# A change to a kernel

A Trainium2 kernel in raw Bass. Each change is traced through the code before it is run; then its result is given, and at the end why.

## The inputs

From the reference program:

~~~python
D_MODEL = 1024
BATCH = 1
SEQ = 256
DEPTH = 1
DEC_BATCH = 1
DEC_SEQ = 1024
PAST_LEN = 512
GRID_W = 64
HEAD_DIM = 128
N_HEADS = D_MODEL // HEAD_DIM
N_KV_HEADS = N_HEADS // 4
Q_BLOCK = 128
ROPE_THETA = 10000.0
ATTN_W = N_HEADS * HEAD_DIM
KV_W = N_KV_HEADS * HEAD_DIM
POOL_WINDOWS = (2, 4, 8, 16)
POOL_GROUPS = len(POOL_WINDOWS)
POOL_W = D_MODEL // 2
POOL_GC = POOL_W // POOL_GROUPS
IN_W = ATTN_W + 2 * KV_W + POOL_W + 2 * D_MODEL
N_EXP_GROUPS = 4
EXP_PER_GROUP = 4
N_EXPERTS = N_EXP_GROUPS * EXP_PER_GROUP
TOP_K = 2
D_EXPERT = 256
EPS = 1e-6
kernel_name = "hybrid_diffusion_prefix_gqa_pool_hiermoe_step"
_drawn_inputs = setup_inputs
def setup_inputs(seed: int = 0) -> dict:
    key = jax.random.key(seed)
    ks = jax.random.split(key, 26)
    f32 = jnp.float32
    nrm = lambda k, shape, s: jax.random.normal(k, shape, f32) * s
    return {
        'x_prompt': nrm(ks[0], (BATCH, SEQ, D_MODEL), 1.0),
        'x_sample': nrm(ks[1], (DEC_BATCH, DEC_SEQ, D_MODEL), 1.0),
        'cache_k': nrm(ks[2], (DEC_BATCH, DEPTH, PAST_LEN, N_KV_HEADS, HEAD_DIM), 1.0),
        'cache_v': nrm(ks[3], (DEC_BATCH, DEPTH, PAST_LEN, N_KV_HEADS, HEAD_DIM), 1.0),
        'c': nrm(ks[4], (DEC_BATCH, D_MODEL), 1.0),
        'c_ctx': nrm(ks[5], (D_MODEL,), 1.0),
        'norm1_g': 1.0 + nrm(ks[6], (DEPTH, D_MODEL), 0.02),
        'norm2_g': 1.0 + nrm(ks[7], (DEPTH, D_MODEL), 0.02),
        'w_ada': nrm(ks[8], (DEPTH, D_MODEL, 6 * D_MODEL), 0.5 * D_MODEL ** -0.5),
        'b_ada': nrm(ks[9], (DEPTH, 6 * D_MODEL), 0.02),
        'w_in': nrm(ks[10], (DEPTH, D_MODEL, IN_W), D_MODEL ** -0.5),
        'q_norm_g': 1.0 + nrm(ks[11], (DEPTH, HEAD_DIM), 0.02),
        'k_norm_g': 1.0 + nrm(ks[12], (DEPTH, HEAD_DIM), 0.02),
        'w_pool': nrm(ks[13], (DEPTH, POOL_GROUPS, POOL_GC, POOL_GC), POOL_GC ** -0.5),
        'pool_scale': 1.0 + nrm(ks[14], (DEPTH, POOL_W), 0.02),
        'w_branch_a': nrm(ks[15], (DEPTH, ATTN_W, D_MODEL), ATTN_W ** -0.5),
        'w_branch_b': nrm(ks[16], (DEPTH, POOL_W, D_MODEL), POOL_W ** -0.5),
        'w_out': nrm(ks[17], (DEPTH, D_MODEL, D_MODEL), D_MODEL ** -0.5),
        'w_router_group': nrm(ks[18], (DEPTH, D_MODEL, N_EXP_GROUPS), D_MODEL ** -0.5),
        'w_router_expert': nrm(ks[19], (DEPTH, D_MODEL, N_EXPERTS), D_MODEL ** -0.5),
        'w_exp_gate': nrm(ks[20], (DEPTH, N_EXPERTS, D_MODEL, D_EXPERT), D_MODEL ** -0.5),
        'w_exp_up': nrm(ks[21], (DEPTH, N_EXPERTS, D_MODEL, D_EXPERT), D_MODEL ** -0.5),
        'w_exp_down': nrm(ks[22], (DEPTH, N_EXPERTS, D_EXPERT, D_MODEL), D_EXPERT ** -0.5),
        'final_norm_g': 1.0 + nrm(ks[23], (D_MODEL,), 0.02),
    }
def setup_inputs(seed=0):
    import zlib
    import numpy as np
    out = dict(_drawn_inputs(seed))
    spreads = {}
    factors = {'cache_k': 8.0,
     'cache_v': 8.0,
     'norm1_g': 2.887,
     'norm2_g': 5.567,
     'q_norm_g': 8.0,
     'k_norm_g': 3.092,
     'pool_scale': 8.0,
     'final_norm_g': 2.902}
    for name, (base, spread) in spreads.items():
        noise = np.random.default_rng([zlib.crc32(name.encode()), seed]).standard_normal(out[name].shape)
        drawn = base * np.exp(spread * noise) if base else spread * noise
        out[name] = __import__('jax').numpy.asarray(drawn.astype(out[name].dtype))
    for name, factor in factors.items():
        out[name] = (out[name] * factor).astype(out[name].dtype)
    return out
~~~

## The kernel

This version passes the check below. Parts that the changes do not touch are left out, as marked.

~~~python
from collections import namedtuple
from contextlib import ExitStack
import numpy as np
import concourse.bass as bass
from concourse import mybir
ALU = mybir.AluOpType
ACT = mybir.ActivationFunctionType
AX = mybir.AxisListType
F32 = mybir.dt.float32
F32R = mybir.dt.float32r
I32 = mybir.dt.int32
P = 128
D = 1024
CTX, LAT, PAST = 256, 1024, 512
TOK = CTX + LAT
TILES = TOK // P
CTX_TILES = CTX // P
# ... lines 18 to 23 left out
EG, EPG, NE, FE = 4, 4, 16, 256
NR = EG + NE
EPS = 1e-6
GRID_W, THETA = 64, 10000.0
# ... lines 28 to 36 left out
HOME, T = 2, 108
FILLS = -(-TOK // T)
HOMES = HOME * NE
WHOLE = float(3 << 22)
SPARE = max(min(k * -(-(TOK - HOME * T) // T), (2 * TOK - (HOME * T - T + 1) * k) // T) for k in range(1, NE + 1))
SLOTS = HOMES + SPARE
# ... lines 43 to 46 left out
    def step(self, ins):
        ins.then_inc(self.sem, 1)
        self.n += 1
        self.eng.wait_ge(self.sem, self.extra + self.n)
# ... lines 51 to 55 left out
def build(nc, io, last_block=99):
    with ExitStack() as ctx:
        base = (nc.sbuf_base + 31) // 32 * 32
        def at(name, shape, dt, off):
            return nc.alloc_sbuf_tensor_at(name, shape, dt, offset=base + off)
# ... lines 61 to 65 left out
        KB = 1024
        RA, RHL, RKV, RW, RS, RC = 0, 40 * KB, 120 * KB, 176 * KB, 200 * KB, 205 * KB
        psum = ctx.enter_context(nc.psum_tensor("psum", [P, 4096], F32))
# ... lines 69 to 86 left out
        rstd = small("rstd", [P, TILES])
# ... lines 88 to 172 left out
        with nc.Block() as block:
# ... lines 174 to 258 left out
            def _(pe):
# ... lines 260 to 356 left out
                def spread(n, j):
                    pe.wait_ge(s["rt_r"], j + 1)
                    pe.wait_ge(s["rs_out"], 2 * j)
                    for t in range(TILES):
                        a = par_sets[j] + TOK + t * P if t < CTX_TILES else AUX[0] + (t - CTX_TILES) * P
                        mm = pe.transpose(psum[:, a:a + P], rt[:, t:t + 1].broadcast_to([P, P]), ident[:])
                    mm.then_inc(s["rs_mm"], 1)
# ... lines 364 to 861 left out
        before_r = at("before_r", [P, P], F32R, RS + 1280)
        ones_r = at("ones_r", [P, P], F32R, RS + 1792)
        shift_logit = at("shift_logit", [P, 2, NR], F32, RS + 2304)
        logits = at("logits", [P, TILES, NR], F32, RS + 2560)
# ... lines 866 to 907 left out
        def over_units(eng, prologue, step, epilogue, own=None, per=0, merge_weights=lambda: None):
# ... lines 909 to 929 left out
        def split_rows(kv, g):
            return slice(None), slice(CTX_TILES + 3 * g, CTX_TILES + 3 * g + 3), slice(kv * HD, (kv + 1) * HD)
        r_at = [RKV + 32 * KB]
# ... lines 933 to 961 stand in the diff
        w_hi_top = routed("w_hi_top", [P, 2 * TILES], F32R)
        w_lo_top = routed("w_lo_top", [P, 2 * TILES])
        id_sum = routed("id_sum", [P, HOMES])
# ... lines 965 to 970 left out
        ids = kept("ids", [P, SLOTS], I32)
# ... lines 972 to 976 left out
        chosen = kept("chosen", [P, 2, TILES, NE], F32)
        ranks = kept("ranks", [P, TILES, NE], F32)
# ... lines 979 to 981 left out
        tabs = {}
# ... lines 983 to 1022 left out
        def over_experts(eng, step, own=None, per=0):
# ... lines 1024 to 1034 left out
        def later(e, n):
# ... lines 1036 to 1042 stand in the diff
            with eng.If(n > 0):
# ... lines 1044 to 1053 left out
        with nc.Block() as block:
            @block.sync
            def _(sp):
# ... lines 1057 to 1142 left out
                sp.dma_start(route[:], io["route"]).then_inc(s["m_consts"], 16)
# ... lines 1144 to 1161 left out
                def step(e, q):
                    if more(e, 2):
                        load_gu(e + 2, q, 0)
                        load_gu(e + 2, q, 1)
                    if later(e, 1) and more(e, 1):
                        load_dn(e + 1, 1 - q)
                sp.wait_ge(s["r_rows"], 4)
                for q in range(2):
                    sp.dma_start(dn_raw[q][:], w_dn[q:q + 1].rearrange("o p k n -> p (o k) n")).then_inc(s[f"e_dn_in{q}"], 16)
                over_experts(sp, step)
                sp.wait_ge(s["e_gu"], 2 * NE)
# ... lines 1173 to 1183 left out
            def _(pool):
                def split(x, w=None):
# ... lines 1186 to 1198 left out
                    nc.gpsimd.tensor_tensor(q_lo[x.par][:], q, q_hi[x.par][:], ALU.subtract).then_inc(s["a_q_lo_r"], 1)
                def step(w, x, n, second=False):
                    if n is not None:
                        split(n, w)
# ... lines 1203 to 1209 left out
                for j in range(2):
                    pool.wait_ge(s["r_rows"], j + 1)
# ... lines 1212 to 1227 left out
                def step(e, q):
                    if more(e, 2):
                        load_x(e + 2, 0)
                        load_x(e + 2, 1)
                    if later(e, 1):
                        add_y(e - 1, 0)
                        add_y(e - 1, 1)
                pool.wait_ge(s["a_fill"], 16 * (TILES + 2))
                pool.wait_ge(s["r_rows"], 3)
                load_x(1, 0)
                load_x(1, 1)
                over_experts(pool, step, own, 4)
                add_y(NE - 1, 0)
# ... lines 1241 to 1243 left out
                own = Tally(pool, s["o_pool_c"])
                def body():
                    pool.wait_ge(s["e_down"], 2 * NE)
                    nc.gpsimd.dma_start(route[:], io["route"]).then_inc(s["o_in"], 16)
                    pool.wait_ge(s["r_rows"], 5)
                    with pool.Fori(0, SPARE) as i:
                        own.enter(i, 3)
                        pass_wait(pool)
                        own.step(nc.gpsimd.tensor_copy(x_row[0][0:T, :], ids[0:T, bass.ds(i + HOMES, 1)]))
# ... lines 1253 to 1266 left out
                pool.sem_inc(s["f_all"], 1)
            @block.tensor
            def _(pe):
# ... lines 1270 to 1291 left out
                def values(x, c):
                    b, g = c % 3, c // 3
                    m, last = uses(x, g), c == x.keys // P - 1
# ... lines 1295 to 1331 left out
                def step(w, x, n, second=False):
                    for g in range(GRP):
                        block_(w, g)
                        if g < GRP - 1:
                            head(x, g + 1)
                    if n is not None:
                        head(n, 0)
                    tail(w)
# ... lines 1340 to 1359 left out
                pe.transpose(psum[0:2 * KC, LG + P:LG + 2 * P], m2[:].rearrange("p c q -> p (c q)"), ident[:]).then_inc(s["m_rows_ps"], 1)
# ... lines 1361 to 1379 left out
                def turn(t):
# ... lines 1381 to 1383 left out
                        mm = pe.transpose(psum[:, TURN + k * P:TURN + (k + 1) * P], x1[:, t, k * P:(k + 1) * P], ident[:])
# ... lines 1385 to 1390 stand in the diff
                                       start=(k == 0), stop=(k == KC - 1))
                    mm.then_inc(s["m_logit"], 1)
                def shift():
                    pe.wait_ge(s["m_wr"], 16)
                    for q in range(2):
                        for k in range(KC):
# ... lines 1397 to 1402 stand in the diff
                    if t == 1:
                        pe.wait_ge(s["m_last"], len(GROUPS))
                    elif t >= 2:
                        pe.wait_ge(s["m_o_gated"], t - 1)
                    if t:
                        pe.wait_ge(s["m_mh"], t + 2)
                    else:
                        pe.wait_ge(s["m_mh"], 1)
# ... lines 1411 to 1416 stand in the diff
# ... lines 1417 to 1429 left out
                    if t == 1:
# ... lines 1431 to 1458 stand in the diff
                    if at_start(e, 1):
                        if e:
                            pe.wait_ge(s["e_x_lo"], r + 1)
                    else:
                        pe.wait_ge(s["e_x_lo"], 2 * e + r)
                    dst = turned_at(Y_PS if at_start(e, r) else XT_PS)
                    for k in range(KC):
                        mm = pe.transpose(dst[:, k // 4, k % 4, :], xg[r][0:T, k * P:(k + 1) * P], ident[0:T, 0:T])
                    mm.then_inc(s["e_turned"], 1)
                def gate_up(e, q, c):
                    pe.wait_ge(s["e_gu_hi"], 2 * e + c + 1)
                    pe.wait_ge(s["e_x_hi"], 2 * e + 2)
                    pe.wait_ge(s["e_x_lo"], 2 * e + 2)
                    if later(e, 1):
                        pe.wait_ge(s["e_gu_s"], 2 * e + c - 1)
                    elif c == 0:
                        pe.wait_ge(s["r_rows"], 3)
                    else:
                        pe.wait_ge(s["r_rows"], 4)
                    for h in range(2):
                        for k in range(KC):
                            pe.matmul(psum[:, GU_PS[c][h]:GU_PS[c][h] + 4 * T], gu_hi[q][:, c, k, h * P:(h + 1) * P], xT[q][:, k, :], start=(k == 0), stop=False)
                    pe.wait_ge(s["e_gu_lo"], 2 * e + c + 1)
# ... lines 1482 to 1502 left out
                def step(e, q):
                    if later(e, 2) and more(e, 1):
                        turn(e + 1, 0)
                    gate_up(e, q, 0)
                    if not later(e, 2):
                        turn(e + 1, 0)
                    if later(e, 1):
                        down(e - 1, 1 - q, 0)
                    if more(e, 1):
                        turn(e + 1, 1)
                    gate_up(e, q, 1)
                    if later(e, 1):
                        down(e - 1, 1 - q, 1)
# ... lines 1516 to 1530 stand in the diff
                    mm.then_inc(s["r_ids_ps"], 1)
                    with pe.Fori(0, SPARE) as i:
# ... lines 1533 to 1572 left out
            def _(act):
# ... lines 1574 to 1585 left out
                def row(x):
# ... lines 1587 to 1592 left out
                def step(w, x, n, second=False):
                    for g in range(GRP):
                        high(w, 3 * g + 1)
                        high(w, 3 * g + 2)
                        if g < GRP - 1:
                            high(w, 3 * g + 3)
                            head(x, g + 1)
                        if second:
                            v_high(1, g)
                    row(w)
                    if n is not None:
                        head(n, 0)
                    high(x, 0)
# ... lines 1606 to 1667 left out
                act.wait_ge(s["m_consts"], 16)
                nc.scalar.copy(before_r[:], tabs["before"]).then_inc(s["m_casts"], 1)
                nc.scalar.copy(ones_r[:], ones[:].broadcast_to([P, P])).then_inc(s["m_casts"], 1)
                for t in range(TILES):
# ... lines 1672 to 1677 left out
                    nc.scalar.activation(rstd[:, t:t + 1], ssq[:, t:t + 1], ACT.Sqrt, bias=eps[:], scale=1.0 / D).then_inc(s["m_rt"], 1)
                    act.wait_ge(s["m_turned"], t + 1)
                    act.wait_ge(s["m_logit"], t)
                    nc.scalar.copy(x1T[:].rearrange("p k n -> p (k n)"), psum[:, TURN:TURN + D]).then_inc(s["m_x1T"], 1)
                act.wait_ge(s["m_mmO"], TILES)
# ... lines 1683 to 1691 stand in the diff
                    if later(e, 2):
# ... lines 1693 to 1722 left out
                def step(e, q):
                    if later(e, 1) and more(e, 1):
                        x_high(e + 1, 1 - q, 0)
                    if more(e, 1):
                        gu_high(e + 1, 1 - q, 0)
                    from_low(e, 0)
                    if not later(e, 1):
                        x_high(1, 1, 0)
                        x_high(1, 1, 1)
                    sigmoid(e, 0)
                    hidden_high(e, q, 0)
                    if later(e, 1):
                        y_out(e - 1, 0)
                        if more(e, 1):
                            x_high(e + 1, 1 - q, 1)
                    if more(e, 1):
                        gu_high(e + 1, 1 - q, 1)
                    dn_high(e, q)
                    from_low(e, 1)
                    sigmoid(e, 1)
                    hidden_high(e, q, 1)
                    if later(e, 1):
                        y_out(e - 1, 1)
# ... lines 1746 to 1774 left out
            def _(dve):
# ... lines 1776 to 1806 left out
                def step(w, x, n, second=False):
                    for g in range(GRP):
                        low(w, 3 * g + 1)
                        if g < GRP - 1:
                            head(x, g + 1)
                        elif n is not None:
                            head(n, 0)
                        low(w, 3 * g + 2)
                        if g < GRP - 1:
                            low(w, 3 * g + 3)
                        if second:
                            v_low(1, g)
                    inverse_sums(x)
                    out(w)
                    low(x, 0)
# ... lines 1822 to 1851 left out
                tt, ts = nc.vector.tensor_tensor, nc.vector.tensor_scalar
# ... lines 1853 to 1906 left out
                for q in range(2):
                    tt(w_scaled[:, q, :, :], w_route[:], m2[:, :, q:q + 1].broadcast_to([P, KC, NR]), ALU.mult).then_inc(s["m_w_scaled"], 1)
                rows = "p k n -> p (k n)"
                def add_out(t):
# ... lines 1911 to 1916 left out
                    dve.sem_inc(s["m_o_gated"], 1)
# ... lines 1918 to 1928 left out
                def modulate(t):
                    q = int(t >= CTX_TILES)
                    dve.wait_ge(row_in["m2", q], ROW_IN["m2"])
# ... lines 1932 to 1937 stand in the diff
                        low(t + 2, t + 4)
                    if t == 2:
                        dve.wait_ge(s["m_cst_ps"], 1)
# ... lines 1941 to 1998 stand in the diff
                dve.wait_ge(s["r_e_w"], 1)
                own.step(ts(v1[:], wexp[:], 1.0, None, ALU.add))
                own.step(nc.vector.reciprocal(v1[:], v1[:]))
                own.step(tt(w_top[:, 0, :], v1[:], psel[:], ALU.mult))
                own.step(tt(w_top[:, 1, :], w_top[:, 0, :], wexp[:], ALU.mult))
                dve.wait_ge(s["r_ids_ps"], 1)
                for j in range(2):
                    ts(x_row[j][0:T, :], psum[0:T, IDS + j:IDS + j + 1], -1.0, 0.0, ALU.add, ALU.max).then_inc(s["r_rows"], 1)
                def split_weights():
                    own.step(nc.vector.tensor_copy(w_hi_top[:], w_top[:].rearrange("p c t -> p (c t)")))
                    own.step(tt(w_lo_top[:], w_top[:].rearrange("p c t -> p (c t)"), w_hi_top[:], ALU.subtract))
                split_weights()
                for c in range(2):
                    own.step(tt(halves(above[:])[:, c, :, 1, :], chosen[:, c], full[:], ALU.mult))
                    own.step(tt(halves(above[:])[:, c, :, 0, :], chosen[:, c], halves(above[:])[:, c, :, 1, :], ALU.subtract))
                ab = [P, 2 * TILES, HOMES]
                above_ = above[:].rearrange("p c t n -> p (c t) n")
# ... lines 2016 to 2023 stand in the diff
                own.step(nc.vector.tensor_copy(id_sum[0:T, :], psum[0:T, IDS:IDS + HOMES]))
                own.step(nc.vector.scalar_tensor_tensor(trash[0:T, :], id_sum[0:T, :], 0.0, tabs["trash"][0:T, 0:HOMES], ALU.is_equal, ALU.mult))
                own.step(nc.vector.scalar_tensor_tensor(out_ids[0:T, 0:HOMES], id_sum[0:T, :], -1.0, trash[0:T, :], ALU.add, ALU.add))
                def slot_table():
                    own.step(tt(fills[:], count[:].unsqueeze(2).broadcast_to([P, NE, FILLS]),
# ... lines 2029 to 2036 left out
                    dve.sem_inc(s["r_rows"], 1)
                tt = nc.vector.tensor_tensor
                def x_low(e, q, r):
                    dve.wait_ge(s["e_x_hi"], 2 * e + r + 1)
                    hi, lo = (xT[q][:, :, (r + d) * T:(r + d + 1) * T].rearrange("p (b k) t -> p b k t", b=2) for d in (0, 2))
                    tt(lo, turned_at(Y_PS if at_start(e, r) else XT_PS), hi, ALU.subtract).then_inc(s["e_x_lo"], 1)
                def gu_low(e, q, c):
                    dve.wait_ge(s["e_gu_hi"], 2 * e + c + 1)
                    tt(gu_lo[q][:, c], gu_raw[q][:, c], gu_hi[q][:, c], ALU.subtract).then_inc(s["e_gu_lo"], 1)
                def dn_low(e, q):
                    dve.wait_ge(s["e_dn_hi"], e + 1)
                    tt(dn_lo[q][:], dn_raw[q][:], dn_hi[q][:], ALU.subtract).then_inc(s["e_dn_lo"], 1)
# ... lines 2049 to 2063 left out
                def step(e, q):
                    if later(e, 1) and more(e, 1):
                        x_low(e + 1, 1 - q, 0)
                    if more(e, 1):
                        gu_low(e + 1, 1 - q, 0)
                    if not later(e, 1):
                        x_low(1, 1, 0)
                        x_low(1, 1, 1)
                    hidden(e, 0)
                    hidden_low(e, q, 0)
                    if later(e, 1) and more(e, 1):
                        x_low(e + 1, 1 - q, 1)
                    if more(e, 1):
                        gu_low(e + 1, 1 - q, 1)
                    else:
                        dn_low(e, q)
                    hidden(e, 1)
                    hidden_low(e, q, 1)
                    if more(e, 1):
                        dn_low(e, q)
# ... lines 2084 to 2089 left out
                def body():
# ... lines 2091 to 2119 left out
                    dve.sem_inc(s["r_onehot"], 1)
# ... lines 2121 to 2123 left out
                    own.step(ts(owner[:], owner[:], float(NE - 1), float(P), ALU.min, ALU.mult))
# ... lines 2125 to 2131 stand in the diff
                    own.step(nc.vector.tensor_copy(w_slot[0:T, HOMES:SLOTS], psum[0:T, WEIGHTS:WEIGHTS + SPARE]))
                    own.step(tt(w_slot[0:T, HOMES:SLOTS], w_slot[0:T, HOMES:SLOTS], psum[0:T, WEIGHTS + SPARE:WEIGHTS + 2 * SPARE], ALU.add))
                    dve.sem_inc(s["r_rows"], 1)
# ... lines 2135 to 2142 left out
                tt, ts = nc.vector.tensor_tensor, nc.vector.tensor_scalar
                def gate(t):
                    dve.wait_ge(landed[t], Y_IN[t])
                    tt(y[t][:], y[t][:], gt2_row[int(t >= CTX_TILES)][:].rearrange("p k n -> p (k n)"), ALU.mult).then_inc(s["f_gated"], 1)
# ... lines 2147 to 2149 left out
                def finish(t):
# ... lines 2151 to 2158 left out
                    for u in (t, t + 1):
                        nc.vector.scalar_tensor_tensor(x1[:, u, :], total(u), rstd[:, u:u + 1], final_g[:], ALU.mult, ALU.mult).then_inc(s["f_normed"], 1)
# ... lines 2161 to 2173 left out
ROUTE_TABLES = [("desc", EG), ("before", P), ("tile0", FILLS), ("upto", NE * NE), ("home", NE), ("slot", SLOTS), ("token", TILES),
                ("col", P), ("row", 1), ("trash", SLOTS)]
ROUTE_W = sum(w for _, w in ROUTE_TABLES)
def route_tables():
    p, rep = np.arange(P), lambda v: np.broadcast_to(np.asarray(v).reshape(1, -1), (P, np.size(v)))
    tabs = {
# ... lines 2180 to 2188 left out
    return np.ascontiguousarray(np.concatenate([tabs[n].astype(np.float32) for n, _ in ROUTE_TABLES], axis=1))
def rope_tables():
# ... lines 2191 to 2193 left out
    pos = np.stack([t // GRID_W, t % GRID_W]).astype(np.float32)
# ... lines 2195 to 2243 left out
    for name, shape in (("y", (TOK, D)), ("out_k", (KV, HD, CTX)), ("out_v", (KV, HD, CTX))):
        io[name] = nc.dram_tensor(name, shape, f32, kind="ExternalOutput").ap()
    for name, shape in (("gates", (2 * KC, P, TOK)), ("poolT", (4, P, TOK)), ("rows", (14 * KC, P)), ("csd", (2, D)), ("h2d", (TOK, D)), ("y_sum", (TOK + 2 * P, D))):
# ... lines 2247 to 2251 left out
~~~

## The check

Each version is built for the chip and then run in the instruction-level simulator with its race detector on. The run must end, and the outputs must be finite and agree with the reference within bounds. A version can fail by a data race, a semaphore race, a deadlock, NaN or inf, wrong values, a read of memory that it has not written, or a refusal by the build. The simulator fills memory that was never written with NaN and refuses most reads of bytes that still belong to an earlier tile.

## Change 1, to the kernel above

~~~diff
--- before.py
+++ after.py
@@ -933,29 +933,40 @@
         def routed(name, shape, dt=F32):
             r_at[0] += (4 * int(np.prod(shape[1:])) + 31) // 32 * 32
             return at(name, shape, dt, r_at[0] - (4 * int(np.prod(shape[1:])) + 31) // 32 * 32)
-        gmax, psel, v1, v2, wexp = (routed(n, [P, TILES]) for n in ("gmax", "psel", "v1", "v2", "wexp"))
-        rsub, geq, gsel = (routed(n, [P, TILES, EG]) for n in ("rsub", "geq", "gsel"))
-        e_in, eeq, rest = (routed(n, [P, TILES, EPG]) for n in ("e_in", "eeq", "rest"))
-        pick = [routed(f"pick{c}", [P, TILES, EPG]) for c in range(2)]
-        by_expert = routed("by_expert", [P, TILES, EG, EPG])
-        picks = routed("picks", [P, TILES, EPG])
-        chosen_tok = routed("chosen_tok", [P, 2, TILES, NE])
-        by_pick = routed("by_pick", [P, 2, TILES, NE])
-        full, row = (routed(n, [P, TILES, NE]) for n in ("full", "row"))
-        either = routed("either", [P, TILES, NE], F32R)
-        rsum = routed("rsum", [P, TILES])
+        EARLY = TILES - 3
+        PARTS = [(0, EARLY), (EARLY, TILES)]
+        e_at = [RA + 32 * KB]
+        def early_routed(name, shape, dt=F32):
+            e_at[0] += (4 * int(np.prod(shape[1:])) + 31) // 32 * 32
+            return at(name, shape, dt, e_at[0] - (4 * int(np.prod(shape[1:])) + 31) // 32 * 32)
+        gmax, psel, v1, v2, wexp = (early_routed(n, [P, TILES]) for n in ("gmax", "psel", "v1", "v2", "wexp"))
+        rsub, geq, gsel = (early_routed(n, [P, TILES, EG]) for n in ("rsub", "geq", "gsel"))
+        e_in, eeq, rest = (early_routed(n, [P, TILES, EPG]) for n in ("e_in", "eeq", "rest"))
+        pick = [early_routed(f"pick{c}", [P, TILES, EPG]) for c in range(2)]
+        picks = early_routed("picks", [P, TILES, EPG])
+        by_expert = early_routed("by_expert", [P, TILES, EG, EPG])
+        either = early_routed("either", [P, TILES, NE], F32R)
+        row = early_routed("row", [P, TILES, NE])
+        chosen_tok = early_routed("chosen_tok", [P, 2, TILES, NE])
+        rsum = early_routed("rsum", [P, TILES])
+        pos = early_routed("pos", [P, 2, TILES])
+        hotT = early_routed("hotT", [P, 2, TILES, HOMES], F32R)
+        assert e_at[0] <= RHL
+        hot_e = [at(f"hot_e{c}", [P, EARLY, T], F32R, RHL + (40 + 8 * c) * KB) for c in range(2)]
+        full = at("full", [P, TILES, NE], F32, RHL + 51 * KB)
+        by_pick = at("by_pick", [P, 2, TILES, NE], F32, RS + 3424)
+        hot_l = routed("hot_l", [P, 2, TILES - EARLY, T], F32R)
         count = routed("count", [P, NE])
         fills = routed("fills", [P, NE, FILLS])
         starts = routed("starts", [P, NE])
         sums = routed("sums", [P, NE, NE])
         past = routed("past", [P, SPARE, NE])
         owner = routed("owner", [P, SPARE])
-        pos, first = (routed(n, [P, 2, TILES]) for n in ("pos", "first"))
+        first = routed("first", [P, 2, TILES])
         posA, posB = (routed(n, [P, 2 * TILES]) for n in ("posA", "posB"))
         above = routed("above", [P, 2, TILES, HOMES])
         hotB = routed("hotB", [P, 2 * TILES, T], F32R)
-        hotT = at("hotT", [P, 2 * TILES, HOMES], F32R, RHL + 40 * KB)
-        hotW = at("hotW", [P, 2 * TILES, 2, HOMES], F32R, RHL + 45 * KB)
+        hotW = routed("hotW", [P, 2 * TILES, 2, HOMES], F32R)
         above_s = at("above_s", [P, 2 * TILES, SPARE], F32, RA)
         hotT_s = at("hotT_s", [P, 2 * TILES, SPARE], F32R, RA + 3 * KB)
         hotW_s = at("hotW_s", [P, 2 * TILES, 2, SPARE], F32R, RA + 6 * KB)
@@ -1036,7 +1047,9 @@
             return not isinstance(e, int) or e >= n
         def more(e, n):
             return not isinstance(e, int) or e + n < NE
-        LG, SHIFT, RANKS, COUNTS, IDS, WEIGHTS = 3072, 3584, 0, 512, 1024, 1536
+        LG, SHIFT, COUNTS, IDS, WEIGHTS = 3072, 3584, 512, 3840, 1536
+        RANKS = (3584, 0)
+        IDS_S = 1024
         TURN = 2048
         def if_spare(eng, body):
             n = eng.value_load(n_spare[0:1, 0:1], min_val=0, max_val=SPARE)
@@ -1385,6 +1398,8 @@
                     mm.then_inc(s["m_turned"], 1)
                 def logit(t):
                     pe.wait_ge(s["m_x1T"], t + 1)
+                    if t >= EARLY:
+                        pe.wait_ge(s["r_mask"], 1)
                     pe.wait_ge(s["m_w_scaled"], 2)
                     for k in range(KC):
                         mm = pe.matmul(psum[:, LG + t * NR:LG + (t + 1) * NR], x1T[:, k, :], w_scaled[:, int(t >= CTX_TILES), k, :],
@@ -1397,6 +1412,28 @@
                             mm = pe.matmul(psum[:, SHIFT + q * NR:SHIFT + (q + 1) * NR], mods[:, 3 * KC + k, q:q + 1].broadcast_to([P, P]), w_route[:, k, :],
                                            start=(k == 0), stop=(k == KC - 1))
                     mm.then_inc(s["m_cst_ps"], 1)
+                masks = either[:].rearrange("p t e -> p (t e)")
+                def early_ranks():
+                    pe.wait_ge(s["r_mask"], 2)
+                    pe.wait_ge(s["m_casts"], 2)
+                    n = EARLY * NE
+                    pe.matmul(psum[:, RANKS[0]:RANKS[0] + n], before_r[:], masks[:, 0:n], start=True, stop=False)
+                    for d in range(1, EARLY):
+                        mm = pe.matmul(psum[:, RANKS[0] + d * NE:RANKS[0] + n], ones_r[:], masks[:, 0:n - d * NE], start=False, stop=(d == EARLY - 1))
+                    mm.then_inc(s["r_ranks"], 1)
+                def early_totals():
+                    pe.wait_ge(s["m_o_gated"], TILES - 1)
+                    n = TILES - EARLY
+                    for t in range(EARLY):
+                        pe.matmul(psum[:, RANKS[1]:RANKS[1] + n * NE].rearrange("p (t e) -> p t e", e=NE), ones_r[:],
+                                  either[:, t:t + 1, :].broadcast_to([P, n, NE]), start=(t == 0), stop=False)
+                def token_ids(hot, c, t, first=False, last=False):
+                    return pe.matmul(psum[0:T, IDS:IDS + HOMES], hot, hotT[:, c, t, :], start=first, stop=last)
+                def early_ids():
+                    pe.wait_ge(s["r_onehot"], 1)
+                    for c in range(2):
+                        for t in range(EARLY):
+                            token_ids(hot_e[c][:, t, :], c, t, first=(c == 0 and t == 0))
                 def out(t):
                     j = t % 2
                     o = 1024 * j
@@ -1411,6 +1448,8 @@
                         pe.wait_ge(s["m_wo_hi"], KC)
                         pe.wait_ge(s["m_wo_lo"], KC)
                     for k in range(KC):
+                        if t == TILES - 1 and k == 2:
+                            early_ranks()
                         if t == 0 and k == KC - 1:
                             pe.wait_ge(s["m_mh"], 2)
                         for w in (wo_hi, wo_lo):
@@ -1431,28 +1470,30 @@
                         shift()
                 for t in range(TILES):
                     out(t)
+                early_totals()
+                early_ids()
                 turn(TILES - 1)
                 logit(TILES - 1)
-                pe.wait_ge(s["r_mask"], 1)
-                pe.wait_ge(s["m_casts"], 2)
-                n = TILES * NE
-                m = either[:].rearrange("p t e -> p (t e)")
-                pe.matmul(psum[:, RANKS:RANKS + n], before_r[:], m, start=True, stop=False)
-                for d in range(1, TILES):
-                    mm = pe.matmul(psum[:, RANKS + d * NE:RANKS + n], ones_r[:], m[:, 0:n - d * NE], start=False, stop=(d == TILES - 1))
+                pe.wait_ge(s["r_mask"], 3)
+                late = masks[:, EARLY * NE:]
+                n = (TILES - EARLY) * NE
+                pe.matmul(psum[:, RANKS[1]:RANKS[1] + n], before_r[:], late, start=False, stop=False)
+                for d in range(1, TILES - EARLY):
+                    mm = pe.matmul(psum[:, RANKS[1] + d * NE:RANKS[1] + n], ones_r[:], late[:, 0:n - d * NE], start=False, stop=(d == TILES - EARLY - 1))
                 mm.then_inc(s["r_ranks"], 1)
-                pe.matmul(psum[:, COUNTS:COUNTS + n], ones_r[:], m, start=True, stop=True).then_inc(s["r_ranks"], 1)
-                for c in range(2 * TILES):
-                    if c % TILES == 0:
-                        pe.wait_ge(s["r_onehot"], c // TILES + 1)
-                    mm = pe.matmul(psum[0:T, IDS:IDS + HOMES], hotB[:, c, :], hotT[:, c, :], start=(c == 0), stop=(c == 2 * TILES - 1))
+                pe.matmul(psum[:, COUNTS:COUNTS + TILES * NE], ones_r[:], masks, start=True, stop=True).then_inc(s["r_ranks"], 1)
+                for c in range(2):
+                    pe.wait_ge(s["r_onehot"], 2 + c)
+                    for t in range(EARLY, TILES):
+                        mm = token_ids(hot_l[:, c, t - EARLY, :], c, t, last=(c == 1 and t == TILES - 1))
                 mm.then_inc(s["r_ids_ps"], 1)
-                def slot_weights(first):
-                    pe.wait_ge(s["r_onehot"], 3)
-                    for c in range(first, first + TILES):
-                        mm = pe.matmul(psum[0:T, WEIGHTS:WEIGHTS + 2 * HOMES], hotB[:, c, :], hotW[:, c, :, :].rearrange("p n s -> p (n s)"),
-                                       start=(c == 0), stop=(c == 2 * TILES - 1))
-                    if first:
+                def slot_weights(c):
+                    pe.wait_ge(s["r_onehot"], 4)
+                    for t in range(TILES):
+                        hot = hot_e[c][:, t, :] if t < EARLY else hot_l[:, c, t - EARLY, :]
+                        mm = pe.matmul(psum[0:T, WEIGHTS:WEIGHTS + 2 * HOMES], hot, hotW[:, c * TILES + t, :, :].rearrange("p n s -> p (n s)"),
+                                       start=(c == 0 and t == 0), stop=(c == 1 and t == TILES - 1))
+                    if c:
                         mm.then_inc(s["r_weights_ps"], 1)
                 def turn(e, r):
                     pe.wait_ge(s[f"e_xg{r}"], 16 * e + 16)
@@ -1516,15 +1557,15 @@
                 slot_weights(0)
                 turn(0, 0)
                 turn(0, 1)
-                slot_weights(TILES)
+                slot_weights(1)
                 over_experts(pe, step)
                 down(NE - 1, 1, 0)
                 down(NE - 1, 1, 1)
                 def body():
-                    pe.wait_ge(s["r_onehot"], 4)
+                    pe.wait_ge(s["r_onehot"], 5)
                     pe.wait_ge(s["e_y"], 2 * NE)
                     for c in range(2 * TILES):
-                        mm = pe.matmul(psum[0:T, IDS:IDS + SPARE], hotB[:, c, :], hotT_s[:, c, :], start=(c == 0), stop=(c == 2 * TILES - 1))
+                        mm = pe.matmul(psum[0:T, IDS_S:IDS_S + SPARE], hotB[:, c, :], hotT_s[:, c, :], start=(c == 0), stop=(c == 2 * TILES - 1))
                     for c in range(2 * TILES):
                         mm = pe.matmul(psum[0:T, WEIGHTS:WEIGHTS + 2 * SPARE], hotB[:, c, :], hotW_s[:, c, :, :].rearrange("p n s -> p (n s)"),
                                        start=(c == 0), stop=(c == 2 * TILES - 1))
@@ -1683,9 +1724,9 @@
                 for c in range(2):
                     act.wait_ge(s[f"e_gu_in0{c}"], 16)
                     nc.scalar.copy(gu_hi[0][:, c], gu_raw[0][:, c]).then_inc(s["e_gu_hi"], 1)
-                act.wait_ge(s["r_g_max"], 1)
+                act.wait_ge(s["r_g_max"], 2)
                 nc.scalar.activation(rsub[:], rsub[:], ACT.Exp).then_inc(s["r_e_sum"], 1)
-                act.wait_ge(s["r_e_dif"], 1)
+                act.wait_ge(s["r_e_dif"], 2)
                 nc.scalar.activation(wexp[:], v2[:], ACT.Exp).then_inc(s["r_e_w"], 1)
                 def x_high(e, q, r):
                     act.wait_ge(s["e_turned"], 2 * e + r + 1)
@@ -1932,6 +1973,67 @@
                     dve.wait_ge(row_in["sh2", q], ROW_IN["sh2"])
                     own.step(nc.vector.scalar_tensor_tensor(h2[t % 2][:], x1[:, t, :], rstd[:, t:t + 1], m2_row[q][:].rearrange(rows), ALU.mult, ALU.mult))
                     tt(h2[t % 2][:], h2[t % 2][:], sh2_row[q][:].rearrange(rows), ALU.add).then_inc(s["m_h2"], 1)
+                def halves(x):
+                    return x.rearrange("p c t (e h) -> p c t h e", h=HOME)
+                def choose(a, b):
+                    g4, g44 = [P, b - a, EG], [P, b - a, EG, EPG]
+                    desc = tabs["desc"].unsqueeze(1).broadcast_to(g4)
+                    def first_max(hot, eq, x, top):
+                        own.step(nc.vector.reduce_max(top, x, AX.X))
+                        own.step(tt(eq, x, top.unsqueeze(2).broadcast_to(g4), ALU.is_equal))
+                        own.step(tt(eq, eq, desc, ALU.mult))
+                        own.step(nc.vector.reduce_max(rsum[:, a:b], eq, AX.X))
+                        own.step(tt(hot, eq, rsum[:, a:b].unsqueeze(2).broadcast_to(g4), ALU.is_equal))
+                    dve.wait_ge(s["m_logit"], b)
+                    own.step(tt(logits[:, a:b, :], psum[:, LG + a * NR:LG + b * NR].rearrange("p (t n) -> p t n", n=NR),
+                                rstd[:, a:b].unsqueeze(2).broadcast_to([P, b - a, NR]), ALU.mult))
+                    dve.wait_ge(s["m_consts"], 16)
+                    if b < TILES:
+                        dve.sem_inc(s["r_mask"], 1)
+                    for q, (c, d) in enumerate(((a, CTX_TILES), (max(a, CTX_TILES), b))):
+                        if c < d:
+                            own.step(tt(logits[:, c:d, :], logits[:, c:d, :], shift_logit[:, q:q + 1, :].broadcast_to([P, d - c, NR]), ALU.add))
+                    gl, group = logits[:, a:b, 0:EG], gsel[:, a:b]
+                    first_max(group, geq[:, a:b], gl, gmax[:, a:b])
+                    own.step(tt(rsub[:, a:b], gl, gmax[:, a:b].unsqueeze(2).broadcast_to(g4), ALU.subtract))
+                    dve.sem_inc(s["r_g_max"], 1)
+                    el = logits[:, a:b, EG:NR].rearrange("p t (g e) -> p t g e", e=EPG)
+                    own.step(tt(by_expert[:, a:b], el, group.unsqueeze(3).broadcast_to(g44), ALU.mult))
+                    own.step(nc.vector.reduce_sum(e_in[:, a:b], by_expert[:, a:b].rearrange("p t g e -> p t e g"), AX.X))
+                    first_max(pick[0][:, a:b], eeq[:, a:b], e_in[:, a:b], v1[:, a:b])
+                    own.step(nc.vector.scalar_tensor_tensor(rest[:, a:b], pick[0][:, a:b], -3.0e38, e_in[:, a:b], ALU.mult, ALU.add))
+                    first_max(pick[1][:, a:b], eeq[:, a:b], rest[:, a:b], v2[:, a:b])
+                    own.step(tt(picks[:, a:b], pick[0][:, a:b], pick[1][:, a:b], ALU.add))
+                    def spread(out, x):
+                        return tt(out.rearrange("p t (e g) -> p t g e", g=EG), group.unsqueeze(3).broadcast_to(g44), x[:, a:b].unsqueeze(2).broadcast_to(g44), ALU.mult)
+                    own.step(spread(either[:, a:b], picks))
+                    dve.sem_inc(s["r_mask"], 1)
+                    own.step(tt(v2[:, a:b], v2[:, a:b], v1[:, a:b], ALU.subtract))
+                    dve.sem_inc(s["r_e_dif"], 1)
+                    for c in range(2):
+                        own.step(spread(chosen[:, c, a:b], pick[c]))
+                    for c in range(2):
+                        own.step(tt(chosen_tok[:, c, a:b], chosen[:, c, a:b], tabs["token"][:, a:b].unsqueeze(2).broadcast_to([P, b - a, NE]), ALU.mult))
+                def home_rows(a, b):
+                    part = int(a > 0)
+                    dve.wait_ge(s["r_ranks"], part + 1)
+                    rank = psum[:, RANKS[part]:RANKS[part] + (b - a) * NE].rearrange("p (t e) -> p t e", e=NE)
+                    own.step(ts(full[:, a:b], rank, float(T), None, ALU.is_ge))
+                    own.step(nc.vector.scalar_tensor_tensor(row[:, a:b], full[:, a:b], -float(T), rank, ALU.mult, ALU.add))
+                    if not part:
+                        own.step(nc.vector.tensor_copy(ranks[:, a:b], rank))
+                    for c in range(2):
+                        own.step(tt(by_pick[:, c, a:b], row[:, a:b], chosen[:, c, a:b], ALU.mult))
+                    own.step(nc.vector.reduce_sum(pos[:, :, a:b], by_pick[:, :, a:b], AX.X))
+                    bb = [P, b - a, T]
+                    col = tabs["col"][:, 0:T].unsqueeze(1).broadcast_to(bb)
+                    for c in range(2):
+                        own.step(tt(halves(hotT[:])[:, c, a:b, 1, :], chosen_tok[:, c, a:b], full[:, a:b], ALU.mult))
+                        own.step(tt(halves(hotT[:])[:, c, a:b, 0, :], chosen_tok[:, c, a:b], halves(hotT[:])[:, c, a:b, 1, :], ALU.subtract))
+                        own.step(tt(hot_l[:, c] if part else hot_e[c][:], pos[:, c, a:b].unsqueeze(2).broadcast_to(bb), col, ALU.is_equal))
+                        if part or c:
+                            dve.sem_inc(s["r_onehot"], 1)
+                    return rank
                 for t in range(TILES):
                     add_out(t)
                     if t + 2 < TILES:
@@ -1941,58 +2043,16 @@
                         own.step(nc.vector.tensor_copy(shift_logit[:].rearrange("p q n -> p (q n)"), psum[:, SHIFT:SHIFT + 2 * NR]))
                     inverse_root(t)
                     modulate(t)
-                dve.wait_ge(s["m_logit"], TILES)
-                own.step(tt(logits[:], psum[:, LG:LG + TILES * NR].rearrange("p (t n) -> p t n", n=NR), rstd[:].unsqueeze(2).broadcast_to([P, TILES, NR]), ALU.mult))
-                for q, (a, b) in enumerate(((0, CTX_TILES), (CTX_TILES, TILES))):
-                    own.step(tt(logits[:, a:b, :], logits[:, a:b, :], shift_logit[:, q:q + 1, :].broadcast_to([P, b - a, NR]), ALU.add))
-                dve.wait_ge(s["m_consts"], 16)
-                g4 = [P, TILES, EG]
-                desc = tabs["desc"].unsqueeze(1).broadcast_to(g4)
-                def first_max(hot, eq, x, top):
-                    own.step(nc.vector.reduce_max(top, x, AX.X))
-                    own.step(tt(eq[:], x, top.unsqueeze(2).broadcast_to(g4), ALU.is_equal))
-                    own.step(tt(eq[:], eq[:], desc, ALU.mult))
-                    own.step(nc.vector.reduce_max(rsum[:], eq[:], AX.X))
-                    own.step(tt(hot[:], eq[:], rsum[:].unsqueeze(2).broadcast_to(g4), ALU.is_equal))
-                gl = logits[:, :, 0:EG]
-                first_max(gsel, geq, gl, gmax[:])
-                own.step(tt(rsub[:], gl, gmax[:].unsqueeze(2).broadcast_to(g4), ALU.subtract))
-                dve.sem_inc(s["r_g_max"], 1)
-                el = logits[:, :, EG:NR].rearrange("p t (g e) -> p t g e", e=EPG)
-                g44 = [P, TILES, EG, EPG]
-                own.step(tt(by_expert[:], el, gsel[:].unsqueeze(3).broadcast_to(g44), ALU.mult))
-                own.step(nc.vector.reduce_sum(e_in[:], by_expert[:].rearrange("p t g e -> p t e g"), AX.X))
-                first_max(pick[0], eeq, e_in[:], v1[:])
-                own.step(nc.vector.scalar_tensor_tensor(rest[:], pick[0][:], -3.0e38, e_in[:], ALU.mult, ALU.add))
-                first_max(pick[1], eeq, rest[:], v2[:])
-                own.step(tt(picks[:], pick[0][:], pick[1][:], ALU.add))
-                own.step(tt(either[:].rearrange("p t (e g) -> p t g e", g=EG), gsel[:].unsqueeze(3).broadcast_to(g44), picks[:].unsqueeze(2).broadcast_to(g44), ALU.mult))
-                dve.sem_inc(s["r_mask"], 1)
-                own.step(tt(v2[:], v2[:], v1[:], ALU.subtract))
-                dve.sem_inc(s["r_e_dif"], 1)
-                for c in range(2):
-                    own.step(tt(chosen[:, c].rearrange("p t (e g) -> p t g e", g=EG), gsel[:].unsqueeze(3).broadcast_to(g44), pick[c][:].unsqueeze(2).broadcast_to(g44), ALU.mult))
-                te, cte = [P, TILES, NE], [P, 2, TILES, NE]
-                token = tabs["token"].unsqueeze(2).broadcast_to(te)
-                for c in range(2):
-                    own.step(tt(chosen_tok[:, c], chosen[:, c], token, ALU.mult))
-                def halves(x):
-                    return x.rearrange("p c t (e h) -> p c t h e", h=HOME)
-                dve.wait_ge(s["r_ranks"], 1)
-                rank = psum[:, RANKS:RANKS + TILES * NE].rearrange("p (t e) -> p t e", e=NE)
-                own.step(ts(full[:], rank, float(T), None, ALU.is_ge))
-                own.step(nc.vector.scalar_tensor_tensor(row[:], full[:], -float(T), rank, ALU.mult, ALU.add))
-                for c in range(2):
-                    own.step(tt(by_pick[:, c], row[:], chosen[:, c], ALU.mult))
-                own.step(nc.vector.reduce_sum(pos[:], by_pick[:], AX.X))
-                hot = hotT[:].rearrange("p (c t) n -> p c t n", c=2)
+                    if t == EARLY:
+                        choose(0, EARLY)
+                    if t == TILES - 2:
+                        home_rows(0, EARLY)
+                choose(EARLY, TILES)
+                rank = home_rows(EARLY, TILES)
+                te = [P, TILES, NE]
                 flat = pos[:].rearrange("p c t -> p (c t)")
                 bb = [P, TILES, T]
                 col = tabs["col"][:, 0:T].unsqueeze(1).broadcast_to(bb)
-                for c in range(2):
-                    own.step(tt(halves(hot)[:, c, :, 1, :], chosen_tok[:, c], full[:], ALU.mult))
-                    own.step(tt(halves(hot)[:, c, :, 0, :], chosen_tok[:, c], halves(hot)[:, c, :, 1, :], ALU.subtract))
-                    tt(hotB[:, c * TILES:(c + 1) * TILES, :], flat[:, c * TILES:(c + 1) * TILES].unsqueeze(2).broadcast_to(bb), col, ALU.is_equal).then_inc(s["r_onehot"], 1)
                 dve.wait_ge(s["r_e_sum"], 1)
                 own.step(nc.vector.reduce_sum(psel[:], rsub[:], AX.X))
                 own.step(nc.vector.reciprocal(psel[:], psel[:]))
@@ -2016,8 +2076,8 @@
                 own.step(tt(hotW[:, :, 0, :], above_, w_hi_top[:].unsqueeze(2).broadcast_to(ab), ALU.mult))
                 tt(hotW[:, :, 1, :], above_, w_lo_top[:].unsqueeze(2).broadcast_to(ab), ALU.mult).then_inc(s["r_onehot"], 1)
                 own.step(ts(ids[0:T, 0:HOMES], psum[0:T, IDS:IDS + HOMES], -1.0, 0.0, ALU.add, ALU.max))
-                own.step(nc.vector.tensor_copy(ranks[:], rank))
-                dve.wait_ge(s["r_ranks"], 2)
+                own.step(nc.vector.tensor_copy(ranks[:, EARLY:TILES], rank))
+                dve.wait_ge(s["r_ranks"], 3)
                 count_ps = psum[:, COUNTS:COUNTS + TILES * NE].rearrange("p (t e) -> p e t", e=NE)
                 own.step(nc.vector.reduce_sum(count[:], count_ps, AX.X))
                 dve.sem_inc(s["r_rows"], 1)
@@ -2125,7 +2185,7 @@
                     own.step(tt(owner[:], owner[:], tabs["row"].broadcast_to([P, SPARE]), ALU.add))
                     own.step(nc.vector.tensor_copy(wrow[:], owner[:]))
                     dve.wait_ge(s["r_ids_ps"], 2)
-                    own.step(nc.vector.tensor_copy(id_sum[0:T, 0:SPARE], psum[0:T, IDS:IDS + SPARE]))
+                    own.step(nc.vector.tensor_copy(id_sum[0:T, 0:SPARE], psum[0:T, IDS_S:IDS_S + SPARE]))
                     own.step(ts(ids[0:T, HOMES:SLOTS], id_sum[0:T, 0:SPARE], -1.0, 0.0, ALU.add, ALU.max))
                     own.step(nc.vector.scalar_tensor_tensor(trash[0:T, 0:SPARE], id_sum[0:T, 0:SPARE], 0.0, tabs["trash"][0:T, HOMES:SLOTS], ALU.is_equal, ALU.mult))
                     own.step(nc.vector.scalar_tensor_tensor(out_ids[0:T, HOMES:SLOTS], id_sum[0:T, 0:SPARE], -1.0, trash[0:T, 0:SPARE], ALU.add, ALU.add))
~~~

### Trace

1. Diff inventory, in order.
- Buffers: routing scratch moves to RA+32K (`early_routed`). `hot_e` goes to RHL+40K/48K, `full` to RHL+51K, `by_pick` to RS+3424. `hot_l` and `hotW` join the `routed` area.
- PSUM constants: `RANKS=(3584, 0)`, `IDS` 1024→3840, new `IDS_S=1024`. COUNTS 512 and WEIGHTS 1536 stay.
- PE: `logit(t>=7)` waits `r_mask` 1. New `early_ranks`, `early_totals`, `early_ids`; late ranks, ids and slot weights are reshaped. `r_onehot` thresholds become 1, 2, 3, 4, 5.
- ACT: `r_g_max` and `r_e_dif` thresholds become 2.
- DVE: `choose(a,b)` and `home_rows(a,b)` replace the straight-line code; `ranks` is copied in two parts; the `r_ranks` threshold becomes 3.
- Spare path: IDS becomes `IDS_S`.

2. Space in the printed areas. Early area in bytes: five 64 = 320; three 160 = 480; three 160 = 480; two 160 = 320; picks 160; by_expert 640; either 640; row 640; chosen_tok 1280; rsum 64; pos 96; hotT 2*10*32*4 = 2560. The sum is 7680, and the room is 8192, so `assert e_at[0] <= RHL` holds. `hot_e[1]` ends at 48K + 7*108*4 = 52176, below 51K = 52224. `by_pick` starts at 3424, after `logits` ends at 2560+800 = 3360, and ends at 4704 of 5120. Earlier owners of RA+32K and RHL+40K are in lines left out.

3. Can `r_mask` deadlock? TILES=10, EARLY=7. `choose(0,7)` runs on DVE at t=7 and needs `m_logit` 7, that is logit(6). After the loop PE runs only `turn(9)`, `logit(9)`, so logits trail inside `out`; logit(6) would precede or accompany out(7), judging by that remainder. `logit(7)` waits `r_mask` 1, given at DVE t=7 right after the bank 6 read. `early_ranks` sits in out(9) at k=2 and needs `r_mask` 2, also from DVE t=7. `home_rows(0,7)` at t=8 waits `r_ranks` 1 from that point; out(9) needs `m_o_gated` 8, given by add_out(7). No cycle appears.

4. Bank 6 during `choose(0,7)`: the LG read finishes through `own.step` before `r_mask` 1, and the next LG matmul, logit(7), waits for it. Late logits wait `m_logit` 10. Counts: `r_mask` is 1 and 2 in the early call and 3 in the late one, since `if b < TILES` skips one. These agree with the PE waits.

5. Rank arithmetic. Early: n=112, columns 3584..3696, `before_r` plus shifted `ones_r` for d=1..6. Late: `early_totals` adds each early tile's count to all three late tiles, start at t=0, in columns 0..48; then `before_r` and d=1,2 with start False. Does anything clear bank 0 between? `early_ids` is in bank 7, `turn(9)` in banks 4-5, `logit(9)` in bank 6. Bits survive. Is bank 0 free? out(8) used columns 0..1023, and `pe.wait_ge(s["m_o_gated"], TILES - 1)` is 9, so add_out(8) has read it.

6. Bank 7 before the experts. SHIFT 3584..3624 is copied at DVE t=2, before `early_ranks`. `early_ids` starts with start=True in the same bank as RANKS[0], which clears bits but not data; the rank reads (`full`, `row`, `ranks`) precede the `r_onehot` 1 that `early_ids` awaits. Late ids accumulate with start False on the bits set by the early ones. This part is ordered, including the collision rule.

7. One-hot counts: early 1; late c=0 gives 2, c=1 gives 3; `hotW` gives 4; the spare path waits 5. `slot_weights` waits 4. ACT gets two increments each of `r_g_max` and `r_e_dif`. `hotB` loses its printed main-path writer; the spare path still reads it. `flat`, `bb` and `col` are kept although no printed later line uses them; the filling lines there are left out.

8. Who still reads IDS late? After `r_ids_ps`, DVE makes `x_row[0]`, `x_row[1]` (`r_rows` 1, 2). Later, after the last `hotW` write (`r_onehot` 4), it reads IDS for `ids`, copies ranks, reduces counts (`r_rows` 3), then reads it again: `tensor_copy(id_sum[0:T, :], psum[0:T, IDS:IDS + HOMES])`. These now touch columns 3840..3872 of bank 7. Which PE writes can reach bank 7 in that span?

9. PE after the ids: `slot_weights(0)`, `turn(0, 0)`, `turn(0, 1)`, `slot_weights(1)`. `slot_weights(0)` waits only `r_onehot` 4, which precedes both late reads. `turn(0, r)` waits `e_xg{r}` 16 and, because `if e:` is false for e=0, nothing more. The gather behind `e_xg` follows `pool.wait_ge(s["r_rows"], j + 1)`, that is 1 and 2, also before those reads.

10. Where does `turn` write? `turned_at(Y_PS if at_start(e, r) else XT_PS)`; the constants are left out, but the needs fix much. A turned half has `dst[:, k // 4, k % 4, :]`, four 108-column blocks (432) per bank, two banks. `gate_up` needs four banks (c, h) of 4*T = 432 columns. The two halves of expert 0 cannot share a place, since `turn(0, 1)` waits for no read of the first; so they occupy four banks.

11. Can those be banks other than 4..7? Before the change, ranks, counts and ids sat in banks 0, 1 and 2, and their late DVE reads were equally unordered with `turn(0, r)`. Banks 0-2 are thus excluded by the passing version. With bank 3 holding WEIGHTS, being accumulated around the turns, only 4-7 fit. `gate_up` waiting `r_rows` 3 for c=0 and 4 for c=1 matches GU in banks 0-3: ranks and counts first, ids and weights next. Those waits guarded the old IDS bank; no wait guards the new one.

12. The overlap. With the two halves in banks 4-7, one has its k=4..7 blocks in bank 7, about 3584..4016. Block k=6 covers 3800..3908, which includes IDS 3840..3872. So PE transposes write bytes that DVE still reads for `ids` or `id_sum`. Could timing hide it? The gather has to land, but its latency is no order, and `id_sum` comes several stepped ops after `r_onehot` 4. Even with disjoint bytes, a TensorE write and a VectorE read of one bank and quadrant collide, as the Trainium skill's PSUM page states.

13. Remaining: `IDS_S` in bank 2 is used only after `e_y` 2*NE, and its reader waits `r_ids_ps` 2. COUNTS in bank 1 is written after `m_o_gated` 9, so it is clear of out(8).

14. Weighing: semaphore counts, rank sums and printed space close. The IDS move to bank 7 leaves late DVE reads unordered with expert 0's turned tiles; the placement rests on bank counting rather than a printed constant. A data race in PSUM is the expected first failure, with wrong ids the consequence if it went undetected.

Verdict before the run: it fails with a data race (chance of passing: 14 in 100).

### Result

The version failed with a data race.

~~~text
PsumBankConflict: PSUM bank conflict (core 0): PE WRITE(psum) and the earlier DVE READ(psum) both use PSUM bank 7, partitions 0-31, and nothing orders them: the earlier instruction is DVE instruction #1154 and engine PE is only synchronized with DVE instructions through #1150.
Prior Instruction I-10815 : DVE TensorCopy out=[dt.float32@id_sum_3177_set:[[32, 108], [1, 32]]] in=[dt.float32@psum_set+3840:[[4096, 108], [1, 32]]]  update:S[b4_dve_c]++1
Current Instruction I-7312 :  PE Matmult out=[dt.float32@psum_set+3584:[[4096, 128], [1, 108]]] in=[dt.float32@ident_49_set:[[128, 108], [1, 108]], dt.float32@xg1_3202_set+512:[[1024, 108], [1, 128]]] start_tensor_calc=True stop_tensor_calc=True is_transpose=True tile_size=(128, 128) tile_position=(0, 0) 
~~~

## Trying a fix

Steps 8 to 12 found this: DVE #1154 is the `id_sum` copy from 3840, the PE transpose `turn(0, 1)` at k=4, writing `xg1` columns to 3584 in bank 7. PE knows DVE through #1150 only. `r_rows` 3 must cover that copy, and this turn must await it.

~~~diff
--- before.py
+++ after.py
@@ -1501,4 +1501,6 @@
                         if e:
                             pe.wait_ge(s["e_x_lo"], r + 1)
+                        elif r:
+                            pe.wait_ge(s["r_rows"], 3)
                     else:
                         pe.wait_ge(s["e_x_lo"], 2 * e + r)
@@ -2081,6 +2083,6 @@
                 count_ps = psum[:, COUNTS:COUNTS + TILES * NE].rearrange("p (t e) -> p e t", e=NE)
                 own.step(nc.vector.reduce_sum(count[:], count_ps, AX.X))
+                own.step(nc.vector.tensor_copy(id_sum[0:T, :], psum[0:T, IDS:IDS + HOMES]))
                 dve.sem_inc(s["r_rows"], 1)
-                own.step(nc.vector.tensor_copy(id_sum[0:T, :], psum[0:T, IDS:IDS + HOMES]))
                 own.step(nc.vector.scalar_tensor_tensor(trash[0:T, :], id_sum[0:T, :], 0.0, tabs["trash"][0:T, 0:HOMES], ALU.is_equal, ALU.mult))
                 own.step(nc.vector.scalar_tensor_tensor(out_ids[0:T, 0:HOMES], id_sum[0:T, :], -1.0, trash[0:T, :], ALU.add, ALU.add))
~~~

Both late reads of IDS now precede `r_rows` 3, and `turn(0, 1)` waits for it; half 0 must lie outside bank 7. DVE reaches that increment from ranks, ids and one-hots that PE finished earlier, so no cycle appears, and every count stays. The open risk is a fault hidden behind this one: reuse of the moved buffers or the spare path's `hotB`, whose writer is not printed. Chance of passing: 82 in 100.

The patched version passed the check.

The run confirms that both late `IDS` reads, ended before `r_rows` 3, clear bank 7 for `turn(0, 1)`. The patch cures the race, unrun on a chip. It also places that turn after the ranks copy and the count reduction, an order that this race did not need. "one-hots that PE finished earlier" is wrong: DVE writes them. "half 0 must lie outside bank 7" rests on left-out lines (`at_start`, `Y_PS`, `XT_PS`, `turned_at`); the run bears it out. Neither hunk was tested alone.

## Why change 1 failed

The deciding rule is the Trainium skill's PSUM page: a TensorE write and a VectorE read of one bank and quadrant at once collide, whatever the bytes. Before the change ids lay in bank 2, which the first turns evidently did not use, and `gate_up`'s wait for `r_rows` 4 likely guarded it. A chip would be exposed to errors and wrong reads.

The trace in hindsight. The forecast before the first run was right. Steps 8 to 12 decided it. Steps 10 and 11 inferred the turned tiles' place because `Y_PS`, `XT_PS` and `turned_at` are left out; the message settles it for r=1. It does not show the block spacing; with any spacing from 108 to 128 columns, k=6 covers the ids. Step 3 relied on the unprinted part of the `out` loop, and step 2 left earlier owners of the scratch areas open; the patched version, which leaves those parts as they were, passes the simulator.

To carry over. When a PSUM region moves to another bank, list every access to it and every other access to the new bank, and check that each pair from two engines in the same 32-partition quadrant is ordered, since waits that guarded the old bank do not follow the data.
